# A change to a kernel

A Trainium2 kernel in raw Bass. Each change is traced through the code before it is run; then its result is given, and at the end why.

## The inputs

From the reference program:

~~~python
D_MODEL = 1024
BATCH = 1
SEQ = 512
DEPTH = 1
DEC_BATCH = 8
DEC_SEQ = 4
PAST_LEN = 4096
PAGE_SIZE = 128
N_BRANCH = 4
BRANCH_W = D_MODEL // N_BRANCH
GDN_H = 4
GDN_DK = 64
GDN_DV = BRANCH_W // GDN_H
HG_H = 4
HG_DK = 64
HG_DV = BRANCH_W // HG_H
SSD_H = 8
SSD_P = BRANCH_W // SSD_H
SSD_N = 64
SSD_G = 2
ML_H = 4
ML_DK = 64
ML_DV = BRANCH_W // ML_H
CONV_K = 4
CHUNK = 64
D_FF = -(-8 * D_MODEL // (3 * 256)) * 256
EPS = 1e-6
NEG = -1e30
GDN_CONV_W = 2 * GDN_H * GDN_DK + GDN_H * GDN_DV
SSD_CONV_W = SSD_H * SSD_P + 2 * SSD_G * SSD_N
IN_SPLITS = (GDN_CONV_W, GDN_H * GDN_DV, GDN_H, GDN_H,
             HG_H * HG_DK, HG_H * HG_DK, HG_H * HG_DV, HG_H * HG_DV,
             SSD_H * SSD_P, SSD_CONV_W, SSD_H,
             ML_H * ML_DK, ML_H * ML_DK, ML_H * ML_DV, ML_H * ML_DV, ML_H, ML_H,
             N_BRANCH * D_MODEL)
kernel_name = 'hybrid_gdn_hgrn2_ssd_mlstm_step'
~~~

The reference program's inputs, by name, type and shape:

~~~text
x_prompt: float32 [1, 512, 1024]
x_sample: float32 [8, 4, 1024]
c_prompt: float32 [1, 1024]
c_sample: float32 [8, 1024]
state_gdn: float32 [1, 8, 4, 64, 64]
state_gdn_conv: float32 [1, 8, 3, 768]
state_hgrn: float32 [1, 8, 4, 64, 64]
state_ssd: float32 [1, 8, 8, 64, 32]
state_ssd_conv: float32 [1, 8, 3, 512]
state_mlstm_c: float32 [1, 8, 4, 64, 64]
state_mlstm_n: float32 [1, 8, 4, 64]
state_mlstm_m: float32 [1, 8, 4]
ada_w: float32 [1, 1024, 6144]
ada_b: float32 [1, 6144]
norm1_w: float32 [1, 1024]
norm2_w: float32 [1, 1024]
w_in: float32 [1, 1024, 7960]
gdn_conv_w: float32 [1, 4, 768]
gdn_conv_b: float32 [1, 768]
gdn_a_log: float32 [1, 4]
gdn_dt_bias: float32 [1, 4]
gdn_norm_w: float32 [1, 64]
hg_lb_logits: float32 [1, 256]
hg_norm_w: float32 [1, 64]
ssd_conv_w: float32 [1, 4, 512]
ssd_conv_b: float32 [1, 512]
ssd_a_log: float32 [1, 8]
ssd_dt_bias: float32 [1, 8]
ssd_d: float32 [1, 8]
ssd_norm_w: float32 [1, 256]
ml_b_i: float32 [1, 4]
ml_b_f: float32 [1, 4]
ml_norm_w: float32 [1, 64]
w_branch: float32 [1, 4, 256, 1024]
w_out: float32 [1, 1024, 1024]
ffn_w_in: float32 [1, 1024, 5632]
ffn_w_out: float32 [1, 2816, 1024]
final_norm_w: float32 [1024]
~~~

## The kernel

This version passes the check below. Parts that the changes do not touch are left out, as marked.

~~~python
from contextlib import ExitStack
import numpy as np
import concourse.bass as bass
from concourse import mybir
F32 = mybir.dt.float32
F32R = mybir.dt.float32r
U32 = mybir.dt.uint32
ALU = mybir.AluOpType
ACT = mybir.ActivationFunctionType
AX = mybir.AxisListType
P = 128
D = 1024
# ... lines 13 to 20 left out
NT = T // P
# ... lines 22 to 59 left out
def host_constants():
# ... lines 61 to 66 left out
    for n, s in enumerate(LEVELS):
# ... lines 68 to 80 left out
class Chain:
    def __init__(self, sem, stages):
        self.sem, self.stages = sem, stages
        self.at = {(t, name): n for n, (t, name, _) in enumerate(stages)}
# ... lines 85 to 88 left out
    def after(self, eng, t, name):
        eng.wait_ge(self.sem, self.at[(t, name)] + 1)
# ... lines 91 to 152 left out
PAIRS = [0, NT, 2]
# ... lines 154 to 164 left out
RESULT, GROUPS, BANK_FREE, _used = {}, 0, {}, {}
for _u, (_kind, _v) in enumerate(SEQUENCE):
    for _part in {"mix": (2, 3), "ada": (1,), "turn": (0,)}[_kind]:
        _bank = _part % 2 if _kind == "mix" else 0 if _kind == "ada" else 1
        BANK_FREE[(_u, _bank)] = _used.get(_bank, 0)
        _used[_bank] = GROUPS + 1
        RESULT[(_u, _part)] = GROUPS
        GROUPS += 1
ADA_READ = {v: RESULT[(u, 1)] + 1 for u, (kind, v) in enumerate(SEQUENCE) if kind == "ada"}
TILE_DONE = [RESULT[(u, 3)] + 1 for u, (kind, v) in enumerate(SEQUENCE) if kind == "mix"]
# ... lines 175 to 198 left out
SAMPLE_COSTS = {"g_tokens": 0.9, "g_scale": 1.3, "g_bcast": 0.4, "g_diff": 0.7, "g_decay": 0.34, "g_kk": 0.5, "g_lower": 1.0,
# ... lines 200 to 206 left out
                "m_state": 2.0, "m_statec": 2.7, "m_norm": 0.4, "m_normc": 0.5}
def cost(name, engine, t=0):
# ... lines 209 to 213 left out
    return COST[engine]
def shared_order(chains):
    free = {"pe": 0.0, "dve": 0.0, "act": 0.0}
    at = {c: 0 for c in chains}
# ... lines 218 to 220 left out
    mix_tiles = [u for u, (kind, _) in enumerate(SEQUENCE) if kind == "mix"]
    split, stage_ = 1, 0
    for e in range(2):
        when[("lo", 0, e)] = when[("half", -1, e)] = 0.0
    left = {c: sum(cost(name, eng, t) + 0.1 for t, name, eng in stages) for c, stages in chains.items()}
    while unit < UNITS or any(at[c] < len(chains[c]) for c in chains):
        best = None
        for c in chains:
# ... lines 229 to 236 left out
            if best is None or rank < best_rank - 1e-9:
                best, best_rank = (start, c, t, name, eng), rank
        if evac:
            start = max(free["act"], evac[0][0])
            if best is None or start <= best[0]:
                best = (start, "x", evac[0][1], "read", "act")
        late, freed = when.get(("s", NT, "s_statec")), when.get(("x", ADA_READ[6]))
        late = max(late, freed + LOADED) if late is not None and freed is not None else None
        if split < (EARLY if late is None else len(mix_tiles)):
            e, side = stage_ // 2, stage_ % 2
            need = ("hi", split, e) if side else ("half", split - (1 if split == len(mix_tiles) - 1 else 2), e)
            if need in when:
                eng = "dve" if side else "act"
                start = max(free[eng], when[need], late if split >= EARLY else 0.0)
                if best is None or start <= best[0]:
                    best = (start, "x", split, ("lo" if side else "hi") + str(e), eng)
        if unit < UNITS:
# ... lines 254 to 258 left out
            if kind == "mix":
                needs.append(("lo", v, part_ // 2))
            behind = kind == "mix" and v >= EARLY
            filler = unit >= EARLY
            known = all(n in when for n in needs) and not (behind and late is None)
# ... lines 264 to 271 left out
            if known and (best is None or start < best[0]):
                best = (start, "x", unit, f"part{part_}", "pe")
        start, c, t, name, eng = best
        if c == "x" and name == "read":
# ... lines 276 to 278 left out
        elif c == "x" and eng != "pe":
# ... lines 280 to 284 left out
        elif c == "x":
# ... lines 286 to 301 left out
    while evac:
        out.append(("x", evac.pop(0)[1], "read", "act"))
    return out
def trunk(nc, A, O):
    ctx = ExitStack()
    with ctx:
# ... lines 308 to 312 left out
        ps = ctx.enter_context(nc.psum_tensor("ps", [P, 8, 512], F32))
# ... lines 314 to 335 left out
        twice = [("ring", [P, R, SLOT]),
# ... lines 337 to 339 left out
                 ("high", [P, KD, TA]),
# ... lines 341 to 343 left out
        guards = [nc.sbuf_tensor(name, shape, F32) for name, shape in twice]
        ring, hT, pj, scr, _, kg, MTr, Rr = (g.__enter__() for g in guards)
# ... lines 346 to 397 left out
        def piece(m):
            if m < M_GATE:
                n, e = first["z"] + m // 2, m % 2
                return n, ring[:, n % R, :].rearrange("p (k c) -> p k c", k=KD)[:, :, e * P:(e + 1) * P]
            if m < M_WOUT:
                n, e = first["gate"] + (m - M_GATE) // 2, m % 2
                return n, ring[:, n % R, :].rearrange("p (k e c) -> p k e c", k=KD, e=2)[:, :, e, :]
            if m < M_FFA:
                n, e = first["wout"] + (m - M_WOUT) // 2, m % 2
                return n, ring[:, n % R, :].rearrange("p (k c) -> p k c", k=KD)[:, :, e * P:(e + 1) * P]
            if m < M_FFB:
                n, e = first["ffa"] + (m - M_FFA) // 2, m % 2
                return n, ring[:, n % R, :].rearrange("p (k e c) -> p k e c", k=KD, e=2)[:, :, e, :]
            n = first["ffb"] + m - M_FFB
            return n, ring[:, n % R, 0:PIECE].rearrange("p (k c) -> p k c", c=P)
        def parts(m):
            if m < M_WOUT:
                return (b[m % 2][:, 0:KD * P].rearrange("p (k c) -> p k c", c=P) for b in (w_hi, w_lo))
            if m < M_FFB:
                at = W0 + WD * ((0, 3)[m % 2] if m < M_FFA else (0, 5, 3)[(m - M_FFA) % 3])
                where = ((at, KD * P), (at + WD, KD * P))
            else:
                where = (((W0 + 4 * WD, PIECE), (W0 + 4 * WD + PIECE, PIECE)), ((W0, PIECE), (W0 + PIECE, PIECE)))[m % 2]
            return (scr_parts[:, at:at + n].rearrange("p (k c) -> p k c", c=P) for at, n in where)
# ... lines 422 to 426 left out
        def raw_unit(s, parts=False):
            n = first["ffa"] + CL + s
            return n, (ring_parts if parts else ring)[:, n % R, :].rearrange("p (k e c) -> p k e c", k=KD, e=2)
# ... lines 430 to 462 left out
        w_split_hi, w_split = sem("w_split_hi"), sem("w_split")
# ... lines 464 to 481 left out
        x_done, x_read = sem("x_done"), sem("x_read")
# ... lines 483 to 492 left out
        gdn = Chain(gdn_s, [s for t in (PRE, *PAIRS) for s in gdn_stages(t)])
        hgrn = Chain(hgrn_s, [s for t in (PRE, *PAIRS) for s in hgrn_stages(t)])
        rest = Chain(rest_s, [s for t in (PRE, *tiles) for s in ssd_stages(t)] + [s for t in tiles for s in mlstm_stages(t)])
        order = shared_order({"g": gdn.stages, "h": hgrn.stages, "s": rest.stages})
# ... lines 497 to 508 left out
        for u, (kind, v) in enumerate(SEQUENCE):
# ... lines 510 to 528 left out
        def _(sp):
# ... lines 530 to 536 left out
            def load(kind, slot, idx):
                full = ring[:, slot, :]
                if kind in ("ada1", "ada2", "mixer", "z", "wout"):
                    src = kp({"ada1": "ada_w", "ada2": "ada_w", "mixer": "w_in", "z": "w_in", "wout": "w_out"}[kind])
# ... lines 541 to 545 left out
                    for h in range(2):
                        sp.dma_start(dst[:, 4 * h:4 * h + 4, :], src[:, 4 * h:4 * h + 4, bass.ds(c0, 256)]).then_inc(w_in_slot[slot], 16)
                elif kind == "gate":
# ... lines 549 to 552 left out
                elif kind == "ffa":
# ... lines 554 to 561 left out
            def vectors():
# ... lines 563 to 570 left out
                for n, name in enumerate(("gdn_norm_w", "hg_norm_w", "ml_norm_w")):
# ... lines 572 to 603 left out
            def store(dst, src):
                sp.dma_start(dst, src).then_inc(stored, 16)
# ... lines 606 to 614 left out
            for n in range(R + 2, len(loads)):
# ... lines 616 to 622 left out
                if n == SSD_OUT:
                    rest.after(sp, NT, "s_statec")
# ... lines 625 to 630 left out
                if n == GDN_OUT:
                    gdn.after(sp, NT, "g_statec")
                    qheads(O[10][0], Q_g, "gdn")
                if n == HGRN_OUT:
                    hgrn.after(sp, NT, "h_statec")
                    qheads(O[12][0], Q_h, "hgrn")
                if n == 7:
                    pre.after(sp, 0, "xc")
                    sp.dma_start(x_out, part(0, KD * TA)).then_inc(d_xout, 16)
                    sp.dma_start(s_hist[0:3 * NB, :], A["state_ssd_conv"][0].rearrange("b k c -> (b k) c")).then_inc(d_hist, 16)
                    pre.after(sp, 0, "norm1")
# ... lines 642 to 660 left out
            for idx in range(counts["gate"]):
                if idx < 2:
                    sp.wait_ge(x_done, TILE_DONE[EARLY + 2 * idx + 1])
                else:
                    sp.wait_ge(w_split, 2 * idx - 2)
                load("gate", slot_of("gate", idx), idx)
                if idx == 1:
                    hgrn.after(sp, PAIRS[-1], "h_outc1")
                    lift_weights(0)
                    rest.after(sp, NT, "m_normc")
                    lift_weights(1)
                    qheads(O[15][0], Q_c, "mlstm")
                if idx in (2, 3, 4):
                    out, S = ((4, S_h), (2, S_g), (7, S_c))[idx - 2]
                    if idx == 3:
                        gdn.after(sp, PAIRS[-1], "g_outc11")
# ... lines 677 to 688 left out
            for idx in range(R):
                sp.wait_ge(w_split, M_GATE + 2 * (counts["gate"] - R + idx) + 2)
# ... lines 691 to 693 left out
            for idx in range(R):
                sp.wait_ge(w_split, M_WOUT + 2 * idx + 2)
                load("ffa", slot_of("ffa", idx), idx)
            for idx in range(R, counts["ffa"]):
                if idx - R < CL:
                    sp.wait_ge(w_split, M_FFA + 2 * (idx - R) + 2)
# ... lines 700 to 705 left out
            with sp.Fori(0, 3) as i:
                for r in range(R):
                    sp.wait_ge(w_split, i * R + (M_FFB + r + 1))
# ... lines 709 to 721 left out
        def _(pool):
# ... lines 723 to 731 left out
            for chain, name, tl, po, so, d in ((gdn, "g_tailc", g_tail, O[3], O[11], d_tail_g), (rest, "s_tailc", s_tail, O[6], O[14], d_tail_s)):
                chain.after(pool, PRE, name)
# ... lines 734 to 738 left out
        def _(pe):
# ... lines 740 to 773 left out
            pre.after(pe, 0, "ctc")
# ... lines 775 to 804 left out
            def three(out, wh, wl, hi, lo, start, stop):
                mm(out, wh, hi, start, False)
                mm(out, wl, hi, False, False)
                return mm(out, wh, lo, False, stop)
            def unit_part(u, part_):
                kind, v = SEQUENCE[u]
                bank = part_ % 2 if kind == "mix" else 0 if kind == "ada" else 1
                if (part_ < 2 if kind == "mix" else part_ == 0) and BANK_FREE[(u, bank)]:
                    pe.wait_ge(x_read, BANK_FREE[(u, bank)])
                if kind == "mix":
# ... lines 815 to 817 left out
                    wh, (_, wl) = mix_hi(v, e), mix_weights(v, e)
# ... lines 819 to 825 left out
                elif kind == "ada":
# ... lines 827 to 829 left out
                else:
                    pe.wait_ge(x_read, ADA_READ[v])
# ... lines 832 to 845 left out
            def tails(feats, hist, bank):
                for n in range(len(feats)):
                    tr(ps[:, bank + 1, 256 + n * 24:256 + (n + 1) * 24], hist[0:3 * NB, n * P:(n + 1) * P])
                for n, f in enumerate(feats):
# ... lines 850 to 942 left out
            def gdn_pe():
                gdn.begin(pe, PRE, "g_tail")
                pe.wait_ge(x_read, units_through(GV + 1))
# ... lines 946 to 955 left out
                for t in PAIRS:
# ... lines 957 to 965 left out
                    if t == 0:
                        rest.after(pe, PRE, "s_rcolc2")
# ... lines 968 to 990 left out
                    for side, queries in enumerate((kb, pj[:, GQ:GQ + 2, c])):
# ... lines 992 to 1157 left out
            def hgrn_pe():
# ... lines 1159 to 1164 left out
                for t in PAIRS:
# ... lines 1166 to 1202 left out
                    for n, S in enumerate((S_h, S_h1, S_h2, S_h3)):
# ... lines 1204 to 1210 left out
            def rest_pe():
# ... lines 1212 to 1219 left out
                for n in range(3):
                    rest.begin(pe, PRE, f"s_rcol{n}")
                    for t in range(2 * n, min(2 * n + 2, NT + 1)):
                        c0, w = t * P, (P if t < NT else NS)
                        for m, src in enumerate((RS(scr), RK(scr), Vr, RN(scr))):
                            last = tr(ps[0:w, 2 + t % 2, m * NR:(m + 1) * NR], src[0:NR, c0:c0 + w])
# ... lines 1226 to 1228 left out
                pe.wait_ge(x_read, units_through(SC))
# ... lines 1230 to 1232 left out
                for t in range(NT + 1):
# ... lines 1234 to 1260 left out
                    if t < NT:
# ... lines 1262 to 1277 left out
                        for b, S in enumerate((S_s, S_s1)):
# ... lines 1279 to 1306 left out
                for t in range(NT + 1):
# ... lines 1308 to 1312 left out
                    if t == 0:
                        pe.wait_ge(x_read, units_through(MV + 1))
# ... lines 1315 to 1331 left out
                    block_scores(t, 2, pj[:, MK:MK + 2, c], pj[:, MQ:MQ + 2, c]).then_inc(rest_s, 1)
                    yield
                    if t < NT:
                        rest.begin(pe, t, "m_out0")
                        chunk_outputs(2, bV, bD, bKd, True).then_inc(rest_s, 1)
                        yield
                        rest.begin(pe, t, "m_out1")
                        state_outputs(2, (S_c, S_cn1[:, 0]), f(bQ))
                        state_outputs(2, (S_n, S_cn1[:, 1]), f(bQ), P).then_inc(rest_s, 1)
                        yield
                    else:
                        rest.begin(pe, t, "m_out")
                        pe.wait_ge(d_q["mlstm"], 128)
                        vals = lambda h: bV[0:w, h * DK:(h + 1) * DK]
                        on = lambda h: ones[0:w, 0:DK]
                        outputs(t, 2, vals, v(bD), S_c, Q_c, f(bQ), 0)
                        outputs(t, 2, on, v(bD), S_n, Q_n[:, :, :].unsqueeze(3).to_broadcast([P, 2, NB, DK]), f(bQ), 256).then_inc(rest_s, 1)
                        yield
                    rest.begin(pe, t, "m_den")
                    for p in range(2):
                        last = bcast2(ps[:, 2, p * w:(p + 1) * w], R_M + 2 * p, 1, Vr[0:NR, c])
                    last.then_inc(rest_s, 1)
                    yield
                    if t == NT:
                        rest.begin(pe, t, "m_state")
                        q_increments(bKd, b_Ue, 2).then_inc(rest_s, 1)
                        yield
                        rest.begin(pe, t, "m_norm")
                        for h in range(4):
                            last = mm(ps[half(h % 2), 2, h // 2 * NB:(h // 2 + 1) * NB], bKd[0:NS, h * DK:(h + 1) * DK],
                                      cst[0:NS, K_OWN:K_OWN + NB])
                        last.then_inc(rest_s, 1)
                        yield
            gens = {"g": gdn_pe(), "h": hgrn_pe(), "s": rest_pe()}
            for chain, t, name, engine in order:
                if engine == "pe" and chain == "x":
                    unit_part(t, int(name[-1]))
                elif engine == "pe":
                    next(gens[chain])
            def product(m, bank, hi, lo, start=True, stop=True, at=None, tiles_split=None, tiles=act_split):
                pe.wait_ge(w_split, (m if at is None else at) + 1)
                wh, wl = parts(m)
                n = len(hi)
                for k in range(n):
                    if tiles_split is not None:
                        pe.wait_ge(tiles, tiles_split + k + 1)
                    for h in range(2):
                        c = slice(h * HN, (h + 1) * HN)
                        o = ps[:, bank + h, 0:HN]
                        mm(o, wh[:, k, :], hi[k][:, c], start and k == 0, False)
                        mm(o, wl[:, k, :], hi[k][:, c], False, False)
                        last = mm(o, wh[:, k, :], lo[k][:, c], False, stop and k == n - 1)
                last.then_inc(w_done, 1)
            h_parts = [h_hi[:, k, :] for k in range(KD)], [h_lo[:, k, :] for k in range(KD)]
            for k in range(M_WOUT + LAG):
                if k < M_WOUT:
                    if k >= 2:
                        pe.wait_ge(gate_read, k - 1)
                    product(k, 2 * (k % 2), *h_parts)
                if 2 <= k < 6:
                    n = k - 2
                    mid.begin(pe, 0, f"o_ss{n}")
                    for f in range(2):
                        for h in range(2):
                            last = mm(ps[:, 4 + 2 * f + h, 0:HN], ones if n == 2 else b64, rms[n][f][:, h * HN:(h + 1) * HN])
                    last.then_inc(mid_s, 1)
                if k >= M_GATE + LAG:
                    j = k - M_GATE - LAG
                    d, n = j // 4, j % 4
                    if j < 4:
                        pe.wait_ge(branch_ready, j + 1)
                    if n == 0:
                        pe.wait_ge(d_wb[d % 2], 16 * (d // 2 + 1))
                    if j >= 2:
                        pe.wait_ge(lin_read, j - 1)
                    for h in range(2):
                        for kk in range(2):
                            last = mm(ps[:, 4 + 2 * (j % 2) + h, 0:HN], wb_slot[d % 2][:, 2 * n + kk, :],
                                      pj[:, BR[2 * n + kk], h * HN:(h + 1) * HN], kk == 0, kk == 1)
                    last.then_inc(lin_done, 1)
            pe.drain().then_inc(mid_s, 1)
            for j in range(KD):
                if j >= 2:
                    pe.wait_ge(tile_read, tiles_before["wout"] + j - 1)
                product(M_WOUT + j, 2 * (j % 2), m_hi, m_lo, tiles_split=0 if j == 0 else None)
            mid.begin(pe, 0, "ss2")
            for n in range(2):
                sum_squares(n)
            pe.drain().then_inc(mid_s, 1)
            pe.wait_ge(act_split, KD + 1)
            def ffa(idx, par):
                later = not isinstance(idx, int) or idx >= 2
                if later:
                    pe.wait_ge(tile_read, idx + (tiles_before["ffa"] - 1))
                product(M_FFA + 2 * idx, 2 * par, *h_parts)
                if later:
                    pe.wait_ge(lin_read, idx + (4 * KD - 1))
                product(M_FFA + 2 * idx + 1, 4 + 2 * par, *h_parts)
            pe.wait_ge(w_split, M_FFA + 2)
            for k in range(KD):
                pe.wait_ge(act_split, KD + 2 + k)
                for e in range(2):
                    wh, wl = parts(M_FFA + e)
                    for h in range(2):
                        c = slice(h * HN, (h + 1) * HN)
                        last = three(ps[:, 4 * e + h, 0:HN], wh[:, k, :], wl[:, k, :], h_hi[:, k, c], h_lo[:, k, c], k == 0, k == KD - 1)
                    if k == KD - 1:
# ... lines 1439 to 1446 left out
            def unit(s):
                b0, b1, b2, b3 = sw_banks(s)
                _, low_ = raw_unit(s, True)
# ... lines 1450 to 1503 left out
            mid.after(pe, 0, "colc3")
# ... lines 1505 to 1509 left out
        def _(act):
# ... lines 1511 to 1525 left out
            def rsqrt(chain, name, dst, src, scale):
                chain.begin(act, 0, name)
                act.wait_ge(zeroed, 2)
                act.activation(dst, src, ACT.Ln, scale=scale, bias=colp[:, 3:4])
                act.drain()
                act.activation(dst, dst, ACT.Exp, scale=-0.5)
                act.drain().then_inc(chain.sem, 1)
            two = lambda b: b.rearrange("p (h n) -> p h n", h=2)
            def weights_high(i, e):
                raw, _ = mix_weights(i, e)
                n = load_of[("mixer", i // 2)]
                landed(act, n % R, n)
                user = i - 1 if i == last_tile else i - 2
                if user >= 0 and e == 0:
                    act.wait_ge(x_half, user + 1)
                elif user >= 0:
                    act.wait_ge(x_done, TILE_DONE[user])
                act.activation(mix_hi(i, e), raw, ACT.Copy).then_inc(x_split_hi, 1)
            act.wait_ge(x_summed, 1)
            rsqrt(pre, "rs1", two(rstd[:, :]), ps[:, 4:6, 0:HN], 1.0 / D)
            for e in range(2):
                weights_high(0, e)
# ... lines 1548 to 1558 left out
            def read_group(g):
                act.wait_ge(x_done, g + 1)
                u, part_ = READ_OF[g]
                kind, v = SEQUENCE[u]
                if kind == "mix":
                    f, h = 2 * MIX_ORDER[v // 2] + v % 2, part_ % 2
                    if f == SZ:
                        act.wait_ge(q_out["ssd"], 128)
                    act.activation(pj[:, f, h * HN:(h + 1) * HN], ps[:, h, 0:HN], ACT.Copy).then_inc(x_read, 1)
                elif kind == "ada":
                    act.activation(rstd[:, 0:512], ps[:, 0, :], ACT.Copy).then_inc(x_read, 1)
                else:
                    c0 = 16 + 4 * v
                    act.activation(mod[:, c0:c0 + 4, :].rearrange("p c b -> p (c b)"), ps[:, 1, 0:36], ACT.Copy).then_inc(x_read, 1)
            def gdn_act():
                for n, f in enumerate(CONV_G):
                    gdn.begin(act, PRE, f"g_silu{n}")
                    act.activation(pj[:, f, :], g_acc[:, 544 * (n % 2):544 * (n % 2 + 1)], ACT.Silu).then_inc(gdn_s, 1)
                    yield
                for n in range(4):
                    gdn.begin(act, PRE, f"g_l2r{n}")
                    x = part(2176 + 544 * n, TA)
                    act.activation(two(x), ps[:, 4:6, 0:HN], ACT.Ln, bias=colp[:, 3:4])
                    act.drain()
                    act.activation(x, x, ACT.Exp, scale=-0.5).then_inc(gdn_s, 1)
                    yield
                for t in PAIRS:
                    w, n4 = (P, 512) if t < NT else (NS, 4 * NS)
                    gdn.begin(act, t, "g_decay")
                    act.activation(gD[0:w, 0:n4], gD[0:w, 0:n4], ACT.Exp).then_inc(gdn_s, 1)
                    yield
                    gdn.begin(act, t, "g_t1")
                    act.activation(gT[0:w, 0:n4], ps[0:w, 4, 0:n4], ACT.Copy).then_inc(gdn_s, 1)
                    yield
                    for n in levels_of(t)[1:]:
                        gdn.begin(act, t, f"g_xc{n}")
                        act.activation(gX[0:w, 0:n4], ps[0:w, 4, 0:n4], ACT.Copy).then_inc(gdn_s, 1)
                        yield
                    gdn.begin(act, t, "g_skc")
                    if t < NT:
                        act.activation(g_w[:, 0:256], ps[:, 4, P:P + 256], ACT.Copy)
                        act.activation(g_sk.rearrange("k (j b x) -> k b j x", j=2, b=2),
                                       ps[:, 4:6, :].rearrange("k b (a x) -> k b a x", x=P)[:, :, 0:4:3, :], ACT.Copy)
                        act.drain().then_inc(gdn_s, 1)
                    else:
                        act.activation(g_sk[:, 0:2 * w], ps[:, 4, 0:2 * w], ACT.Copy).then_inc(gdn_s, 1)
                    yield
            def hgrn_act():
                hgrn.begin(act, PRE, "h_lb1")
                act.activation(hrow[0:1, 0:256], hrow[0:1, 0:256], ACT.Exp).then_inc(hgrn_s, 1)
                yield
                hgrn.begin(act, PRE, "h_lb5")
                act.activation(hcol[:, :, 3:5], hcol[:, :, 3:5], ACT.Ln).then_inc(hgrn_s, 1)
                yield
                hgrn.begin(act, PRE, "h_silu")
                act.wait_ge(x_read, units_through(HI + 1))
                rest.after(act, PRE, "s_w")
                for m in range(2):
                    act.activation(kg[:, m, :], pj[:, HF + m, :], ACT.Sigmoid, scale=-1.0)
                for m in range(2):
                    act.activation(pj[:, HQ + m, :], pj[:, HQ + m, :], ACT.Silu)
                act.drain().then_inc(hgrn_s, 1)
                yield
                a_, b_ = part(C0, TA), part(C0 + 544, TA)
                for f in range(2):
                    for name, x, src in ((f"h_ls{f}", a_, pj[:, HF + f, :]), (f"h_ln{f}", b_, b_)):
                        hgrn.begin(act, PRE, name)
                        act.activation(x, src, ACT.Abs)
                        act.drain()
                        act.activation(x, x, ACT.Exp, scale=-1.0)
                        act.drain()
                        act.activation(x, x, ACT.Ln, bias=1.0).then_inc(hgrn_s, 1)
                        yield
                for t in PAIRS:
                    w = 2 * P if t < NT else NS
                    for n in levels_of(t):
                        hgrn.begin(act, t, f"h_dec{n}")
                        act.activation(hEf[:, 0:2 * w], hEf[:, 0:2 * w], ACT.Exp).then_inc(hgrn_s, 1)
                        yield
                    hgrn.begin(act, t, "h_dec")
                    act.activation(hQ[:, 0:2 * w].rearrange("k (p l) -> k p l", p=2), pj[:, HF:HF + 2, t * P:t * P + w], ACT.Exp)
                    act.activation(hEf[:, 0:2 * w], hEf[:, 0:2 * w], ACT.Exp)
                    act.drain().then_inc(hgrn_s, 1)
                    yield
            def rest_act():
                rest.begin(act, PRE, "s_whi")
                act.wait_ge(d_wsm, 80)
                act.activation(wsm_hi, wsm, ACT.Copy).then_inc(rest_s, 1)
                yield
                rest.begin(act, PRE, "s_rb")
                act.wait_ge(d_row, 96)
                z, e, ln = (rowbuf(scr, n) for n in range(3))
                act.activation(two(Vr[0:32, :]), ps[R_I:P, 2:4, 0:HN], ACT.Sigmoid)
                act.activation(e, z, ACT.Abs)
                act.activation(colp[0:NR, 1:2], colp[0:NR, 1:2], ACT.Exp)
                act.drain()
                act.activation(e, e, ACT.Exp, scale=-1.0)
                act.drain()
                act.activation(ln, e, ACT.Ln, bias=1.0)
                act.drain().then_inc(rest_s, 1)
                yield
                rest.begin(act, PRE, "s_rexp")
                act.activation(Er[0:NR, :], Er[0:NR, :], ACT.Exp)
                act.activation(RK(scr), RK(scr), ACT.Exp)
                act.activation(Vr[R_M:NR, :], MTr[R_M:NR, :], ACT.Exp, scale=-1.0)
                act.drain().then_inc(rest_s, 1)
                yield
                for n, f in enumerate(CONV_S):
                    rest.begin(act, PRE, f"s_silu{n}")
                    act.activation(pj[:, f, :], s_acc[:, 544 * (n % 2):544 * (n % 2 + 1)], ACT.Silu).then_inc(rest_s, 1)
                    yield
                for name, n in (("s_decay", 8), ("m_decay", 4)):
                    for t in range(NT + 1):
                        w, l = (P, DK) if t < NT else (NS, NS)
# ... lines 1673 to 1686 stand in the diff
                if m < M_FFA and m >= 2:
                    act.wait_ge(w_done, m - 1)
                elif M_FFA <= m < M_FFB:
                    act.wait_ge(w_done, (M_FFA - 1, M_FFA - 8, M_FFA, M_FFA + 1, M_FFA + 2, M_FFA + 3)[m - M_FFA])
                elif at is not None:
# ... lines 1692 to 1699 stand in the diff
                act.wait_ge(w_done, m + 1)
                act.wait_ge(q_out[("gdn", "hgrn")[m // 2]], 64)
                act.activation(two(pj[:, Z_TILES[m], :]), ps[:, 2 * (m % 2):2 * (m % 2) + 2, 0:HN], ACT.Copy).then_inc(gate_read, 1)
            def gate_out(k):
                act.wait_ge(w_done, M_GATE + k + 1)
                if k >= len(gates):
                    act.wait_ge(lin_read, k - len(gates) + 1)
                act.activation(two(gates[k % len(gates)]), ps[:, 2 * (k % 2):2 * (k % 2) + 2, 0:HN], ACT.Sigmoid).then_inc(gate_read, 1)
            def merged_high(d):
                act.wait_ge(merged, d + 1)
                act.activation(m_hi[d], merged_t(pj, d), ACT.Copy).then_inc(act_hi, 1)
            for z in (SZ, SZ + 1):
                act.activation(pj[:, z, :], pj[:, z, :], ACT.Silu).then_inc(z_ready, 1)
            act.drain()
            for z in (MO, MO + 1):
                act.activation(pj[:, z, :], pj[:, z, :], ACT.Sigmoid).then_inc(z_ready, 1)
            for m in range(M_GATE + 2):
                n = m - 2
                high(m + 2)
                if m < M_GATE:
                    z_out(m)
                else:
                    gate_out(m - M_GATE)
                if n >= 0:
                    mid.begin(act, 0, f"o_rs{n}")
                    for f in range(2):
                        act.activation(two(rms[n][f]), ps[:, 4 + 2 * f:6 + 2 * f, 0:HN], ACT.Ln,
                                       scale=1.0 / (P if n == 2 else DK), bias=colp[:, 3:4])
                    act.drain().then_inc(mid_s, 1)
                    for f in range(2):
                        act.activation(rms[n][f], rms[n][f], ACT.Exp, scale=-0.5)
                    act.drain().then_inc(rms_ready, 1)
            act.drain()
            high(M_GATE + 4)
            gate_out(2)
            for z in (GZ, GZ + 1, HG, HG + 1):
                act.activation(pj[:, z, :], pj[:, z, :], ACT.Silu).then_inc(z_ready, 1)
            for k in range(3, 4 * KD):
                if k == GBUF.index(SB):
                    act.wait_ge(q_out["mlstm"], 64)
                if k == len(GBUF):
                    act.wait_ge(branch_ready, 1)
                high(M_GATE + k + 2)
                gate_out(k)
                if k >= LAG + 4 and (k - LAG) % 4 == 0 and k < 4 * KD - 3:
                    merged_high((k - LAG) // 4 - 1)
            for d in range((4 * KD - 4 - LAG) // 4, 6):
                merged_high(d)
            act.wait_ge(lin_done, 4 * KD - 3)
            merged_high(6)
            merged_high(7)
            for j in range(KD):
                high(M_WOUT + j + 2)
            high(M_FFA + 2)
# ... lines 1754 to 1767 left out
            def freed(s, j):
# ... lines 1769 to 1771 left out
                elif s == 1:
# ... lines 1773 to 1780 left out
            def high_b(s):
                _, raw = raw_unit(s)
# ... lines 1783 to 1809 left out
            high(M_FFA + 3)
            high(M_FFA + 4)
# ... lines 1812 to 1815 left out
            high(M_FFA + 5)
# ... lines 1817 to 1839 left out
            high(M_FFB)
# ... lines 1841 to 1852 left out
            high(M_FFB + 1)
# ... lines 1854 to 1857 left out
            with act.Fori(0, 3) as i:
                for r in range(R):
                    high(M_FFB + (2 + r) % R, at=i * R + (M_FFB + 2 + r), n_at=i * R + (first["ffb"] + 2 + r))
            for q in range(2):
                high(M_FFB + 14 + q, at=M_FFB + 14 + q, n_at=first["ffb"] + 14 + q)
# ... lines 1863 to 1866 left out
            mid.after(act, 0, "colc3")
# ... lines 1868 to 1872 left out
        def _(dve):
# ... lines 1874 to 1878 left out
            def ts(out, a, s1, s2, op0, op1=None):
                r = dve.tensor_scalar(out, a, s1, s2, op0, *([op1] if op1 is not None else []))
# ... lines 1881 to 1890 left out
            def done(chain):
                dve.drain().then_inc(chain.sem, 1)
# ... lines 1893 to 1923 left out
            def weights_low(i, e):
                raw, lo = mix_weights(i, e)
                dve.wait_ge(x_split_hi, 2 * i + e + 1)
                dve.tensor_tensor(lo, raw, mix_hi(i, e).bitcast(F32), SUB).then_inc(x_split, 1)
# ... lines 1928 to 1930 left out
            pre.after(dve, 0, "rs1")
# ... lines 1932 to 1948 left out
            def tail_copies(feats, bank, tl, spad):
# ... lines 1950 to 1955 left out
                for m, f in enumerate(feats):
# ... lines 1957 to 1966 left out
            def gdn_pre():
# ... lines 1968 to 1971 left out
                for n, f in enumerate(CONV_G):
# ... lines 1973 to 1979 left out
                for n, f in enumerate((GQ, GQ + 1, GK, GK + 1)):
# ... lines 1981 to 1984 left out
                for n, f in enumerate((GQ, GQ + 1, GK, GK + 1)):
# ... lines 1986 to 1989 left out
            def rest_pre():
# ... lines 1991 to 2065 left out
                for n, f in enumerate(CONV_S):
# ... lines 2067 to 2071 left out
            def hgrn_pre():
# ... lines 2073 to 2077 left out
                rest.after(dve, PRE, "s_w")
# ... lines 2079 to 2122 left out
            def decays(t, w, D, bank, row, chain):
# ... lines 2124 to 2129 left out
                dve.tensor_tensor(D4, D4, neg(t).unsqueeze(1).to_broadcast([w, 4, l]), ADD).then_inc(chain.sem, 1)
            def keep_last(dst, src, t, w, n):
                if t < NT:
                    dve.tensor_copy(dst[:, 0:n, 0:1], src[:, :, w - 1:w])
                else:
                    dve.tensor_copy(dst[:, 0:n, :], src[:, :, ND - 1:w:ND])
            def spread(dst, src, n, v):
                own = cst[0:NS, K_OWN:K_OWN + NB].unsqueeze(2).to_broadcast([NS, NB, v])
                for h in range(n):
                    dve.tensor_tensor(dst[0:NS, h * NB * v:(h + 1) * NB * v].rearrange("m (b v) -> m b v", b=NB),
                                      src(h).unsqueeze(1).to_broadcast([NS, NB, v]), own, MUL)
            def grow(S, e, inc, shape, chain):
# ... lines 2142 to 2211 left out
            def gdn_dve():
                yield from gdn_pre()
                for t in PAIRS:
# ... lines 2215 to 2266 left out
            def gdn_prompt_dve(t):
                heads = lambda x: x.rearrange("m (p q v) -> m q p v", p=2, q=2)
                for j in range(2):
                    c = slice((t + j) * P, (t + j + 1) * P)
                    for b in range(2):
# ... lines 2272 to 2285 left out
                        elif j == 0:
# ... lines 2287 to 2290 left out
            def hgrn_dve():
                yield from hgrn_pre()
                for t in PAIRS:
# ... lines 2294 to 2375 left out
            def rest_dve():
                yield from rest_pre()
                for t in range(NT + 1):
# ... lines 2379 to 2412 left out
                    if t < NT:
                        for b, (S, S_next) in enumerate(((S_s, S_s1), (S_s1, S_s))):
# ... lines 2415 to 2442 left out
                for t in range(NT + 1):
# ... lines 2444 to 2456 left out
                        dve.tensor_copy(eR[:, 0:2, 0:2], Eb[:, :, DK - 1:P:DK])
                    else:
                        keep_last(eR, Eb, t, w, 2)
                    done(rest)
                    yield
                    rest.begin(dve, t, "m_diff")
                    decays(t, w, bD, 2, T_M, rest)
                    yield
                    rest.begin(dve, t, "m_att")
                    by_q = bD[0:w, 0:4 * l].rearrange("m (q x) -> m q x", q=2)
                    dve.scalar_tensor_tensor(out=by_q, in0=ps[0:w, 2:4, 0:2 * l], scalar=DK ** -0.5, in1=by_q, op0=MUL, op1=MUL)
                    done(rest)
                    yield
                    den = bDen
                    if t < NT:
                        for b, (S, S_next) in enumerate(((S_cn, S_cn1), (S_cn1, S_cn))):
                            rest.begin(dve, t, f"m_outc{b}")
                            for p in range(2):
                                dve.scalar_tensor_tensor(out=S_next[:, :, p, :], in0=S[:, :, p, :], scalar=eR[:, p, b:b + 1],
                                                         in1=ps[:, 2 + b, 256:512].rearrange("k (s p v) -> k s p v", s=2, p=2)[:, :, p, :],
                                                         op0=MUL, op1=ADD)
                            if b == 1:
                                for at, dst in ((0, pj[:, MV:MV + 2, c]), (P, f(den))):
                                    dve.tensor_copy(dst.rearrange("k p (b l) -> k b p l", b=2),
                                                    ps[:, 2:4, at:at + P].rearrange("k b (p l) -> k b p l", p=2))
                            done(rest)
                            yield
                    else:
                        rest.begin(dve, t, "m_outc")
                        for q in range(2):
                            dve.tensor_copy(pj[half(q), MV:MV + 2, c], ps[half(q), 2 + q, 0:2 * w].rearrange("k (p l) -> k p l", p=2))
                            dve.tensor_copy(den[half(q), 0:2 * w], ps[half(q), 2 + q, 256:256 + 2 * w])
                        done(rest)
                        yield
                    rest.begin(dve, t, "m_denc")
                    stt(den[:, 0:2 * w], den[:, 0:2 * w], -1.0, den[:, 0:2 * w], MUL, ALU.max)
                    tt(den[:, 0:2 * w], den[:, 0:2 * w], ps[:, 2, 0:2 * w], ALU.max)
                    dve.reciprocal(den[:, 0:2 * w], den[:, 0:2 * w])
                    dve.drain()
                    tt(pj[:, MV:MV + 2, c], pj[:, MV:MV + 2, c], f(den), MUL)
                    if t == NT:
                        spread(b_Ue, lambda h: bV[0:w, h * DK:(h + 1) * DK], 4, DK)
                    done(rest)
                    yield
                    if t == NT:
                        rest.begin(dve, t, "m_statec")
                        grow(Q_c[:, :, :, :], eR[:, 0:2, :].unsqueeze(3).to_broadcast([P, 2, NB, DK]),
                             ps[:, 2:4, :].rearrange("k p (b v) -> k p b v", b=NB), None, rest)
                        done(rest)
                        yield
                        rest.begin(dve, t, "m_normc")
# ... lines 2508 to 2519 stand in the diff
            rest.after(dve, NT, "m_normc")
# ... lines 2521 to 2532 stand in the diff
                mid.begin(dve, 0, f"o_sq{n}")
                if n == 2:
                    dve.wait_ge(z_ready, 2)
                for f in range(2):
                    o = pj[:, BR[2 * n + f], :]
                    if n == 2:
                        tt(o, o, pj[:, gate_t + f, :], MUL)
                    dve.tensor_tensor(rms[n][f], o, o, MUL)
                done(mid)
                low(n + 3)
            for n in range(4):
                gate_t = (GZ, HG, SZ, MO)[n]
                dve.wait_ge(rms_ready, n + 1)
                for f in range(2):
                    o = pj[:, BR[2 * n + f], :]
                    wn = (V_GN, V_HN, V_SN + f, V_MN)[n]
                    stt(o, o, vt[:, wn:wn + 1], rms[n][f], MUL, MUL)
                low(n + 7)
            for n in range(4):
                gate_t = (GZ, HG, SZ, MO)[n]
                if n != 2:
                    dve.wait_ge(z_ready, (6, 8, 2, 4)[n])
                    for f in range(2):
                        o = pj[:, BR[2 * n + f], :]
                        tt(o, o, pj[:, gate_t + f, :], MUL)
                dve.drain().then_inc(branch_ready, 1)
            low(11)
            low(12)
            def merged_low(d):
                dve.wait_ge(act_hi, d + 1)
                dve.tensor_tensor(m_lo[d], merged_t(pj, d), m_hi[d].bitcast(F32), SUB).then_inc(act_split, 1)
            for k in range(4 * KD):
                if M_GATE + k + LAG + 1 < M_WOUT + 2:
                    low(M_GATE + k + LAG + 1)
                dve.wait_ge(lin_done, k + 1)
                dve.wait_ge(gate_read, M_GATE + k + 1)
                lift = ps[:, 4 + 2 * (k % 2):6 + 2 * (k % 2), 0:HN]
                gate_t = two(gates[k % len(gates)])
                out = merged_t(pj, k // 4)
                if k % 4 == 0:
                    dve.tensor_tensor(two(out), gate_t, lift, MUL).then_inc(lin_read, 1)
                    dve.drain()
                else:
                    dve.tensor_tensor(two(Rr[:, :]), gate_t, lift, MUL).then_inc(lin_read, 1)
                    dve.drain()
                    dve.tensor_tensor(out, out, Rr[:, :], ADD)
                    dve.drain()
                    if k % 4 == 3:
                        dve.drain().then_inc(merged, 1)
                if k % 4 == 0 and k >= 8:
                    merged_low(k // 4 - 2)
# ... lines 2584 to 2600 left out
            def square(d):
# ... lines 2602 to 2605 left out
                elif d:
# ... lines 2607 to 2612 left out
            for d in range(KD):
                low(M_WOUT + d + 2)
                residual(M_WOUT + d + 1, d, 16)
                square(d)
            low(M_FFA + 2)
            coefficients(V_N2, 24)
            mid.after(dve, 0, "rs2")
# ... lines 2620 to 2636 left out
            def freed(s, j):
# ... lines 2638 to 2640 left out
                elif s == 1:
# ... lines 2642 to 2653 left out
            def sum_4(s):
                _, raw = raw_unit(s)
# ... lines 2656 to 2659 left out
            def low_a(s, half, n):
                _, raw = raw_unit(s)
                _, out = raw_unit(s, True)
                dve.wait_ge(op_high, 4 * s + n)
                if half is lower:
                    dve.drain()
                dve.tensor_tensor(out[:, half, 0, :], raw[:, half, 0, :], double(s, A_HIGH)[:, half, :].bitcast(F32), SUB).then_inc(op_split, 1)
            def low_b(s, n):
                _, raw = raw_unit(s)
                _, out = raw_unit(s, True)
# ... lines 2670 to 2707 left out
            low(M_FFA + 3)
            low(M_FFA + 4)
# ... lines 2710 to 2723 left out
            low(M_FFA + 5)
# ... lines 2725 to 2759 left out
            low(M_FFB)
# ... lines 2761 to 2770 left out
            low(M_FFB + 1)
            for k in range(11, KF):
                ff_low(k)
            for d in range(KD):
                if d < KD - 1:
                    low(M_FFB + 2 * d + 2)
                    low(M_FFB + 2 * d + 3)
# ... lines 2778 to 2793 left out
    at = NT * D + 2 * D + (idx - R) * SLOT
# ... lines 2795 to 2824 left out
def kernel(**inputs):
# ... lines 2826 to 2833 left out
    outs = [nc.dram_tensor(f"out_{i}_dram", shape, F32, kind="ExternalOutput").ap() for i, shape in enumerate(_OUTS)]
# ... lines 2835 to 2837 left out
~~~

## The check

Each version is built for the chip and then run in the instruction-level simulator with its race detector on. The run must end, and the outputs must be finite and agree with the reference within bounds. A version can fail by a data race, a semaphore race, a deadlock, NaN or inf, wrong values, a read of memory that it has not written, or a refusal by the build. The simulator fills memory that was never written with NaN and refuses most reads of bytes that still belong to an earlier tile.

## Change 1, to the kernel above

~~~diff
--- before.py
+++ after.py
@@ -1673,14 +1673,6 @@
                         rest.begin(act, t, name)
                         act.activation(bD[0:w, 0:n * l], bD[0:w, 0:n * l], ACT.Exp).then_inc(rest_s, 1)
                         yield
-            gens = {"g": gdn_act(), "h": hgrn_act(), "s": rest_act()}
-            for chain, t, name, engine in order:
-                if engine == "act" and chain == "x" and name == "read":
-                    read_group(t)
-                elif engine == "act" and chain == "x":
-                    weights_high(t, int(name[-1]))
-                elif engine == "act":
-                    next(gens[chain])
             def high(m, at=None, n_at=None):
                 n, src = piece(m)
                 landed(act, n % R, n if n_at is None else n_at)
@@ -1692,8 +1684,18 @@
                     act.wait_ge(w_done, at + (-1))
                 hi, _ = parts(m)
                 act.activation(hi, src, ACT.Copy).then_inc(w_split_hi, 1)
-            rest.after(act, NT, "m_normc")
-            high(0)
+            gens = {"g": gdn_act(), "h": hgrn_act(), "s": rest_act()}
+            last_own = max(n for n, (_, _, name, engine) in enumerate(order) if engine == "act" and name != "read")
+            for n, (chain, t, name, engine) in enumerate(order):
+                if engine == "act" and chain == "x" and name == "read":
+                    read_group(t)
+                elif engine == "act" and chain == "x":
+                    weights_high(t, int(name[-1]))
+                elif engine == "act":
+                    next(gens[chain])
+                if n == last_own:
+                    rest.after(act, NT, "m_normc")
+                    high(0)
             hgrn.after(act, PAIRS[-1], "h_outc1")
             high(1)
             def z_out(m):
@@ -2508,12 +2510,19 @@
                         grow(Q_n[:, :, :], eR[:, 0:2, :], ps[:, 2, 0:2 * NB].rearrange("k (p b) -> k p b", p=2), None, rest)
                         done(rest)
                         yield
+            def low(m, at=None):
+                _, src = piece(m)
+                hi, lo = parts(m)
+                dve.wait_ge(w_split_hi, (m if at is None else at) + 1)
+                dve.tensor_tensor(lo, src, hi.bitcast(F32), SUB).then_inc(w_split, 1)
             gens = {"g": gdn_dve(), "h": hgrn_dve(), "s": rest_dve()}
             for chain, t, name, engine in order:
                 if engine == "dve" and chain == "x":
                     weights_low(t, int(name[-1]))
                 elif engine == "dve":
                     next(gens[chain])
+                if (chain, t, name) == ("g", PAIRS[-1], "g_uc11"):
+                    low(0)
             mid.begin(dve, 0, "mod2")
             gdn.after(dve, PAIRS[-1], "g_outc11")
             hgrn.after(dve, PAIRS[-1], "h_outc1")
@@ -2521,12 +2530,7 @@
             dve.wait_ge(x_read, GROUPS)
             tt(mod[:, 16:48, :], mod[:, 16:48, :], ada_bias(16, 48), ADD)
             done(mid)
-            def low(m, at=None):
-                _, src = piece(m)
-                hi, lo = parts(m)
-                dve.wait_ge(w_split_hi, (m if at is None else at) + 1)
-                dve.tensor_tensor(lo, src, hi.bitcast(F32), SUB).then_inc(w_split, 1)
-            for m in range(3):
+            for m in range(1, 3):
                 low(m)
             for n in range(4):
                 gate_t = (GZ, HG, SZ, MO)[n]
~~~

### Trace

1. The hunks in order.
   - ACT, first hunk: the driver loop over `order` is removed from before `def high`.
   - ACT, second hunk: the loop returns after `high`, now enumerated. `rest.after(act, NT, "m_normc")` and `high(0)` fire at index `last_own`, the last ACT entry whose name is not `"read"`. They touch ring slot `first["z"] % R`, `w_hi[0]` and `w_split_hi`.
   - DVE, first hunk: `low` is defined before the driver loop. `low(0)` fires right after ("g", 2, "g_uc11"), touching `w_lo[0]`, `w_hi[0]`, the same ring slot and `w_split`.
   - DVE, second hunk: the later loop becomes `range(1, 3)`.

2. Names and counts. `high` uses `piece`, `landed` and `parts`, all defined earlier. The enumerating `n` sits at block level, while `high`, `weights_high` and the generators bind their own `n`. `high` runs for 0, then 1, then `high(m + 2)` from 2, so each m occurs once. `low` runs for 0, then 1, 2, then `low(n + 3)`. `w_split_hi` still reaches 1 after m=0 and `w_split` reaches 1 after `low(0)`. Each semaphore keeps one incrementing engine in the same order, so threshold m+1 keeps its meaning.

3. Does `low(0)` fire exactly once? `PAIRS = [0, NT, 2]`, so `PAIRS[-1]` is 2. The loop visits every engine's entries, and the triple names one stage of gdn. `low(0)` therefore comes after the DVE's preceding instructions, whichever engine owns that stage. `gdn_prompt_dve` is its likely body; those lines are left out.

4. Suspicion: a cycle between DVE and ACT. DVE stops at `dve.wait_ge(w_split_hi, 1)`. ACT supplies it only after `rest.after(act, NT, "m_normc")`, and m_normc is incremented by DVE itself in `rest_dve`. If m_normc stood after g_uc11 in `order`, both would wait for ever. The order comes from the greedy `shared_order`, whose costs are mostly left out. Printed evidence: SP waits `h_outc1`, then `m_normc` at gate idx 1, then `g_outc11` only at idx 3. That is consistent with rest ending before the last gdn pair, and g_uc11 is near gdn's end. It leans to m_normc being earlier, without proof.

5. Suspicion: ACT is held at `high(0)` while an unread group blocks PE. PE waits `x_read` at `BANK_FREE`, so a read placed after `last_own` could be needed before PE reaches m_norm. `order` takes an entry only when its needs are in `when`, so it is a topological order. If m_normc precedes `last_own`, every read that it depends on also precedes it. If m_normc lies between, a trailing read could matter. The trailing reads should be the late mix tiles (`behind = kind == "mix" and v >= EARLY`), scheduled after `s_statec`. The residual doubt is the same placement as in step 4.

6. Suspicion: `landed` for the z load never comes, because SP waits for a tile that needs a trailing read. Gate load 0 waits `TILE_DONE[EARLY + 1]`, so gates take over the slots of late tiles. The z loads come earlier in the list and so take slots of older occupants. Those occupants' groups would be consumed before the trailing reads. The exact SP waits are left out; nothing printed points to a cycle.

7. Data hazards for `high(0)`. Before, it waited on the same m_normc and followed all ACT work. Now only reads follow it, writing `pj`, `rstd[:, 0:512]` and `mod`; `w_hi[0]` was already written while gdn ran on PE and DVE. Whether `w_hi[0]` shares bytes with a read's source or target: sources are `ps[:, 0:2]`, targets are the three above, and the printed aliases show no scratch there.

8. Data hazards for `low(0)`. Formerly it also stood behind `gdn.after(dve, PAIRS[-1], "g_outc11")`, `h_outc1` and `x_read >= GROUPS`. Now only m_normc, through ACT, covers `w_lo[0]`. If `w_lo[0]` lay on bytes that PE reads for the last gdn product, or that hgrn holds, a race would follow. The buffer map is left out. `high(0)` on half 0 needs m_normc and `high(1)` on half 1 needs h_outc1, which suggests half 0 is rest's scratch. The RAW on `w_hi[0]` is closed by the `w_split_hi` wait, whose increment is attached to the ACT instruction itself. The DVE neighbours are gdn stages with their own buffers.

9. Operands: `ACT.Copy` SBUF to SBUF and an SBUF `tensor_tensor` subtract, unchanged from the passing form. No PSUM is touched by the moved pair.

10. Weighing: the first possible fault is a deadlock if m_normc follows g_uc11, or follows a needed trailing read; next is a race on `w_lo[0]`. Neither is shown by the printed lines. The riskiest new access is the write of `w_lo[0]` before g_outc11, closed as far as visible by `rest.after(act, NT, "m_normc")` followed by `dve.wait_ge(w_split_hi, 1)`. The forecast is a pass.

Verdict before the run: it passes the check (chance of passing: 70 in 100).

### Result

The version failed with a data race.

~~~text
PsumBankConflict: PSUM bank conflict (core 0): PE WRITE(ps) and the earlier Activation READ(ps) both use PSUM bank 0, partitions 0-31, and nothing orders them: the earlier instruction is Activation instruction #250 and engine PE is only synchronized with Activation instructions through #249.
Prior Instruction I-10887 : ACT Activation wait:S[x_done]>=67 out=[dt.float32@pj_set+15776:[[16320, 128], [1, 272]]] in=[dt.float32@ps_set:[[4096, 128], [1, 272]], 0, 1, 0] func=ActivationFunctionType.Copy  update:S[x_read]++1
Current Instruction I-4688 :  PE Matmult wait:S[w_split]>=1 out=[dt.float32@ps_set:[[4096, 128], [1, 272]]] in=[dt.float32r@high_parts_set:[[4352, 128], [1, 272]], dt.float32r@scr_parts_set+5120:[[11520, 128], [1, 128]]] start_tensor_calc=True stop_tensor_calc=False tile_size=(128, 128) tile_position=(0, 0) 
~~~

## Trying a fix

The message names PE's first `product(0, 0, ...)` matmul, a write of bank 0 that waits only for `w_split` >= 1, and ACT's `read_group` of group 66 (`x_done` >= 67), #250, still reading that bank. PE is synchronized with ACT only through #249, likely the Copy in `high(0)`. Formerly the ACT driver loop issued every read before `high(0)`, so `w_split` >= 1 implied them all. The line `if n == last_own:` puts `high(0)` ahead of trailing reads, and the early `low(0)` no longer stands behind `dve.wait_ge(x_read, GROUPS)`. A repair must order `product(0)`, which writes banks 0 and 1, after all reads. One PE wait for `x_read` before the product loop does this, whereas moving `high(0)` or `low(0)` back would undo the change. `product(1)` writes banks 2 and 3 behind `high(1)` and `low(1)`, which still follow the older waits.

~~~diff
--- before.py
+++ after.py
@@ -1384,4 +1384,5 @@
                 last.then_inc(w_done, 1)
             h_parts = [h_hi[:, k, :] for k in range(KD)], [h_lo[:, k, :] for k in range(KD)]
+            pe.wait_ge(x_read, GROUPS)
             for k in range(M_WOUT + LAG):
                 if k < M_WOUT:
~~~

`x_read` is raised once per group by the ACT read itself, so GROUPS means that every read of banks 0 and 1 has completed, including #250. PE has issued all its units before this wait and ACT's reads need nothing from `product`, so no cycle arises. The wait changes no count. The remaining risk is a hidden race on the early write of `w_lo[0]`, whose neighbours are left out; the run reached the product without reporting one, so a pass is likely. Chance of passing: 88 in 100.

The patched version passed the check.

The run confirms the cause: with `pe.wait_ge(x_read, GROUPS)` ahead of the product loop the check passes, though the patched version was not run on a chip. The patch cures the fault and adds no needless order, since `read_group` reads banks 0 and 1 and `product(0)` writes both. It keeps both early calls and gives up only the unsafe overlap. No other printed place needs mending.

## Why change 1 failed

The deciding rule is the Trainium skill's PSUM page: a TensorE write and a ScalarE read must not meet in one bank and quadrant. On a chip that overlap gives `PSUM_COLLISION` and wrong read data, so this fault could corrupt results there. Before the change these lines were protected only through `w_split`: ACT issued `high(0)` after every read, and DVE issued `low(0)` after its wait for `x_read` >= GROUPS: `product` has no `gate_read` wait for k < 2, and the `BANK_FREE` wait stands only in `unit_part`.

The trace in hindsight. Step 8 came nearest: it listed `x_read >= GROUPS` among the lost waits, then tested it only against the bytes of `w_lo[0]`. Step 2's "threshold m+1 keeps its meaning" holds for the count of split pieces, but not for what a waiter had relied on.

Step 7 noted that reads now follow `high(0)` and that their sources are `ps[:, 0:2]`. Step 9's "No PSUM is touched by the moved pair" is true of the pair, but the trace never visited its waiter, `product`.

The printed `o = ps[:, bank + h, 0:HN]`, called with `2 * (k % 2)` and guarded only `if k >= 2`, beside `read_group`'s `ps[:, h, 0:HN]`, showed that a read issued after `high(0)` would conflict. That such a read exists follows from the message, since most of the costs behind `order` are left out. Step 10 is therefore false where it ranks only a deadlock and a race on `w_lo[0]` as possible faults and calls the write of `w_lo[0]` the riskiest access.

The deadlock doubt of steps 4 to 6 did not come true: the patched version keeps both early calls, and its run ends. The checker reported no race on `w_lo[0]` either; its layout is not printed.

To carry over. When work that signals a semaphore is moved ahead of other instructions or waits, find every engine that waits on that semaphore and list which earlier reads and writes the signal used to imply, here the reads of the PSUM bank that the waiter overwrites. Each one that conflicts with what the waiter does next needs some other order if the signal no longer implies it.
